# A change to a kernel

A Trainium2 kernel in raw Bass. Each change is traced through the code before it is run; then its result is given, and at the end why.

## The inputs

From the reference program:

~~~python
D_MODEL = 1024
BATCH = 1
SEQ = 256
DEPTH = 2
DEC_BATCH = 1
DEC_SEQ = 64
PAST_LEN = 256
CHUNK = 64
D_MIX = D_MODEL
CONV_DIM = D_MIX // 2
CONV_W = 3
GLA_HEADS = 4
GLA_DV = D_MIX - CONV_DIM
GLA_HEAD_V = GLA_DV // GLA_HEADS
GLA_HEAD_K = GLA_HEAD_V // 2
GLA_QK = GLA_HEADS * GLA_HEAD_K
GATE_RANK = 16
GATE_TEMP = 16.0
D_FF = 3584
N_EXPERTS = 8
TOP_K = 2
N_DENSE = (DEPTH + 1) // 2
N_MOE = DEPTH // 2
ALPHA = (2 * DEPTH) ** 0.25
BETA = (8 * DEPTH) ** -0.25
LN_EPS = 1e-5
IN_COLS = 3 * CONV_DIM + 2 * GLA_QK + 2 * GLA_DV + GATE_RANK
IN_SPLITS = (CONV_DIM, 2 * CONV_DIM, 3 * CONV_DIM, 3 * CONV_DIM + GLA_QK, 3 * CONV_DIM + 2 * GLA_QK,
             3 * CONV_DIM + 2 * GLA_QK + GLA_DV, 3 * CONV_DIM + 2 * GLA_QK + 2 * GLA_DV)
kernel_name = "hymba_conv_gla_deepnorm_stream_step"
_drawn_inputs = setup_inputs
def setup_inputs(seed: int = 0) -> dict:
    key = jax.random.key(seed)
    ks = jax.random.split(key, 24)
    f32 = jnp.float32
    def nrm(k, shape, scale):
        return jax.random.normal(k, shape, f32) * scale
    return {
        "x_prompt": nrm(ks[0], (BATCH, SEQ, D_MODEL), 1.0),
        "x_sample": nrm(ks[1], (DEC_BATCH, DEC_SEQ, D_MODEL), 1.0),
        "cache_conv": nrm(ks[2], (DEPTH, DEC_BATCH, CONV_W - 1, CONV_DIM), 1.0),
        "state_gla": nrm(ks[3], (DEPTH, DEC_BATCH, GLA_HEADS, GLA_HEAD_K, GLA_HEAD_V), 0.5),
        "ln_mix_g": 1.0 + nrm(ks[4], (DEPTH, D_MODEL), 0.02),
        "ln_mix_b": nrm(ks[5], (DEPTH, D_MODEL), 0.02),
        "w_in": nrm(ks[6], (DEPTH, D_MODEL, IN_COLS), D_MODEL ** -0.5),
        "w_alpha2": nrm(ks[7], (DEPTH, GATE_RANK, GLA_QK), GATE_RANK ** -0.5),
        "b_alpha": nrm(ks[8], (DEPTH, GLA_QK), 0.1),
        "conv_w": nrm(ks[9], (DEPTH, CONV_W, CONV_DIM), CONV_W ** -0.5),
        "gla_norm_g": 1.0 + nrm(ks[10], (DEPTH, GLA_HEAD_V), 0.02),
        "w_out": nrm(ks[11], (DEPTH, D_MIX, D_MODEL), BETA * D_MIX ** -0.5),
        "ln_ffn_g": 1.0 + nrm(ks[12], (DEPTH, D_MODEL), 0.02),
        "ln_ffn_b": nrm(ks[13], (DEPTH, D_MODEL), 0.02),
        "ffn_w_gate": nrm(ks[14], (N_DENSE, D_MODEL, D_FF), D_MODEL ** -0.5),
        "ffn_w_up": nrm(ks[15], (N_DENSE, D_MODEL, D_FF), D_MODEL ** -0.5),
        "ffn_w_down": nrm(ks[16], (N_DENSE, D_FF, D_MODEL), BETA * D_FF ** -0.5),
        "moe_router": nrm(ks[17], (N_MOE, D_MODEL, N_EXPERTS), D_MODEL ** -0.5),
        "moe_w_gate": nrm(ks[18], (N_MOE, N_EXPERTS, D_MODEL, D_FF), D_MODEL ** -0.5),
        "moe_w_up": nrm(ks[19], (N_MOE, N_EXPERTS, D_MODEL, D_FF), D_MODEL ** -0.5),
        "moe_w_down": nrm(ks[20], (N_MOE, N_EXPERTS, D_FF, D_MODEL), BETA * D_FF ** -0.5),
    }
def setup_inputs(seed=0):
    import zlib
    import numpy as np
    out = dict(_drawn_inputs(seed))
    spreads = {}
    factors = {'gla_norm_g': 6.596}
    for name, (base, spread) in spreads.items():
        noise = np.random.default_rng([zlib.crc32(name.encode()), seed]).standard_normal(out[name].shape)
        drawn = base * np.exp(spread * noise) if base else spread * noise
        out[name] = jnp.asarray(drawn.astype(out[name].dtype))
    for name, factor in factors.items():
        out[name] = (out[name] * factor).astype(out[name].dtype)
    return out
~~~

## The kernel

This version passes the check below. Parts that the changes do not touch are left out, as marked.

~~~python
from contextlib import ExitStack
import concourse.bass as bass
from concourse import mybir
F32 = mybir.dt.float32
F32R = mybir.dt.float32r
I32 = mybir.dt.int32
ALU = mybir.AluOpType
ACT = mybir.ActivationFunctionType
AXX = mybir.AxisListType.X
P = 128
UNIT = 2048
RAW = 6
# ... lines 13 to 16 left out
def hybrid_stream_step(nc, x_prompt, x_sample, cache_conv, state_gla, ln_mix_g, ln_mix_b, w_in, w_alpha2,
# ... lines 18 to 20 left out
    DEPTH, D, IN_COLS = w_in.shape
    SEQ, DEC = x_prompt.shape[1], x_sample.shape[1]
    T = SEQ + DEC
    _, _, HEADS, DK, DV = state_gla.shape
    CONV_W, CONV = conv_w.shape[1:]
    RANK = w_alpha2.shape[1]
    F = ffn_w_gate.shape[2]
    E = moe_router.shape[2]
    ALPHA = (2 * DEPTH) ** 0.25
    GATE_TEMP = 16.0
    CHUNK = 64
    KT = D // P
    TT = -(-T // P)
    TOK = [min(P, T - P * t) for t in range(TT)]
    NCH = T // CHUNK
    LAST = SEQ // CHUNK
    PAIRS = HEADS * DK // P
    VT = HEADS * DV // P
    CT = CONV // P
    FC = F // 512
# ... lines 41 to 49 left out
    TQ, TK, TV, TG = 0, 2, 4, 8
# ... lines 51 to 53 left out
    U_OUT = [12, 70]
# ... lines 55 to 83 left out
    PAIR, FINAL = pair_steps(False), pair_steps(True)
# ... lines 85 to 91 left out
    with ctx:
        def sb(name, shape, dt=F32):
            return ctx.enter_context(nc.sbuf_tensor(name, shape, dt))
        def sem(name):
            return ctx.enter_context(nc.semaphore(name))
        raw = sb("raw", [P, RAW * UNIT])
        whi = sb("whi", [P, SPLIT * UNIT], F32R)
        wlo = sb("wlo", [P, SPLIT * UNIT], F32R)
# ... lines 100 to 106 stand in the diff
        lower_e = sb("lower_e", [P, E, E])
        keep = sb("keep", [P, T])
        causal = sb("causal", [P, P], I32)
        cst = sb("cst", [P, 2])
        N_PRM = 4 * DEPTH * KT + DEPTH * PAIRS + DEPTH * CONV_W * CT + DEPTH + DEPTH * (CONV_W - 1) * CT
        prm = sb("prm", [P, N_PRM])
        LRC = 2 * RANK
# ... lines 114 to 120 stand in the diff
        sq_sum = u_mem[:, 3 * T:4 * T]
        more_no = sb("more_no", [P, ROOM, SRC])
        exp_no = sb("exp_no", [P, SRC])
        item_no = sb("item_no", [P, SLOTS])
        rstd = sb("rstd", [P, T])
# ... lines 126 to 138 left out
        proj = sbm("proj", [P, 24, T])
# ... lines 140 to 181 left out
        xt_hi = sbx(rows_a, "xt_hi", [P, TT, D], F32R)
        xt_lo = sbx(rows_a, "xt_lo", [P, TT, D], F32R)
# ... lines 184 to 187 left out
        acc_hi = sbl("acc_hi", [P, TT, D], F32R)
        acc_lo = sbl("acc_lo", [P, TT, D], F32R)
        acc_s = ExitStack()
        acc = sbx(acc_s, "acc", [P, TT, D])
# ... lines 192 to 203 left out
        pick = sbl("pick", [P, TT, 2, P], F32R)
        gT_hi = sbl("gT_hi", [P, TT * P], F32R)
        gT_lo = sbl("gT_lo", [P, TT * P], F32R)
        ident_r = sbl("ident_r", [P, P], F32R)
# ... lines 208 to 241 left out
        ys_sum = sbl("ys_sum", [P, 1])
# ... lines 243 to 249 left out
        ps = [ctx.enter_context(nc.psum_tensor(f"ps{b}", [P, 512], F32)) for b in range(8)]
        raw_landed = [sem(f"raw_landed{r}") for r in range(RAW)]
        hi_ready, lo_ready, unit_used = sem("hi_ready"), sem("lo_ready"), sem("unit_used")
        prm_landed, small_landed, state_landed, half_landed = (sem(n) for n in (
            "prm_landed", "small_landed", "state_landed", "half_landed"))
        x_landed = [sem(f"x_landed{t}") for t in range(TT)]
        const_step, const_ready = sem("const_step"), sem("const_ready")
        lr_split = sem("lr_split")
        prm_turned, prm_ready, x_turned = sem("prm_turned"), sem("prm_ready"), sem("x_turned")
        x_ready, xh_ready, xl_ready = sem("x_ready"), sem("xh_ready"), sem("xl_ready")
        tile_done = sem("tile_done")
        summed, sq_summed, squared, mean_done, msq_done, mean_sq, var_step, ln_var, rstd_ready, centered, scaled = (
            sem(n) for n in ("summed", "sq_summed", "squared", "mean_done", "msq_done", "mean_sq", "var_step", "ln_var",
                             "rstd_ready", "centered", "scaled"))
        by_layer = lambda name: [sem(f"{name}{l}") for l in range(DEPTH)]
# ... lines 265 to 269 left out
            "ds_done", "st_step", "o_done", "o_read", "o_sq", "ms_done", "ms_act", "og_step"))
        silu_done, cv_step, y_conv, rows_ready, rows_turned, rowsT_ready, yh_ready, yl_ready, r_ready = (
# ... lines 272 to 278 stand in the diff
        pick_ready, xg_hi_ready, gb_landed = sem("pick_ready"), sem("xg_hi_ready"), sem("gb_landed")
        job_done, job_read, m_silu, m_hid, hT_hi_ready = (sem(n) for n in (
            "job_done", "job_read", "m_silu", "m_hid", "hT_hi_ready"))
        ys_ready, ys_done, ys_hi_ready, ys_lo_ready = (sem(n) for n in (
            "ys_ready", "ys_done", "ys_hi_ready", "ys_lo_ready"))
        y_parked, last_parked, rows_known, acc_ready, combined, acc_hi_ready, acc_lo_ready = (sem(n) for n in (
            "y_parked", "last_parked", "rows_known", "acc_ready", "combined", "acc_hi_ready",
            "acc_lo_ready"))
        y_fetched = [[sem(f"y_fetched{m}_{t}") for t in range(TT)] for m in range(2)]
        gT_hi_ready = sem("gT_hi_ready")
        r_tok, sum_ready, mean_tok, mean_ready, sq_tok, ln_tok, rs_ready, z_ready = (sem(n) for n in (
            "r_tok", "sum_ready", "mean_tok", "mean_ready", "sq_tok", "ln_tok", "rs_ready", "z_ready"))
        y_ready, y_stored, stored = sem("y_ready"), sem("y_stored"), sem("stored")
# ... lines 292 to 300 left out
        LAYER_STORES = 2 + 2 * PAIRS
        GD_Q, GD_KD = 7, 8
# ... lines 303 to 309 stand in the diff
        SMALL_LOADS = 4
        GATHERS = KT // 2
        OUT_BANKS = [(0, 1), (2, 3), (6, 7)]
# ... lines 313 to 327 left out
        def _(sp):
            def load(n, src, a, i=None, per=0):
                if n >= RAW:
                    sp.wait_ge(lo_ready, upto(2 * (n - RAW + 1), i, 2 * per))
                sp.dma_start(slot(raw, n, RAW, a), src).then_inc(raw_landed[n % RAW], 16)
# ... lines 333 to 341 left out
            def parameters():
                row = 0
                for v, rows_of in ((ln_mix_g, "l (k p) -> (l k) p"), (ln_mix_b, "l (k p) -> (l k) p"),
# ... lines 345 to 347 left out
                    src = v if v is gla_norm_g else v.rearrange(rows_of, p=P)
                    sp.dma_start(prow[row:row + src.shape[0], :], src).then_inc(prm_landed, 16)
                    row += src.shape[0]
                sp.dma_start(w_lr[:], w_in[:, :, AL:AL + RANK].rearrange("l (k p) r -> p l k r", p=P)
                              ).then_inc(small_landed, 16)
# ... lines 353 to 359 stand in the diff
                        sp.dma_start(given[:, l, h, :], state_gla[l, 0, 2 * h:2 * h + 2].rearrange(
                            "a k v -> (a k) v")).then_inc(state_landed, 16)
            for t in range(TT):
                src = x_prompt[0, P * t:P * t + P, :] if t < TT - 1 else x_sample[0]
                sp.dma_start(x_in[0:TOK[t], t, :], src).then_inc(x_landed[t], 16)
            for h, landed in enumerate((half_landed, raw_landed[0])):
                k = slice(KT // 2 * h, KT // 2 * h + KT // 2)
                src = w_in[0, P * k.start:P * k.stop, IN_UNITS[0]:IN_UNITS[0] + 256]
                sp.dma_start(slot(raw, 0, RAW, KT)[:, k, :], src.rearrange("(k p) c -> p k c", p=P)).then_inc(landed, 16)
# ... lines 369 to 393 left out
            sp.wait_ge(xt_done, 2 * TT)
            for a, v in enumerate((ln_ffn_g, ln_ffn_b)):
                sp.dma_start(gb_rows[:, a, :], v[DEPTH - 1:DEPTH, :].to_broadcast([P, D])).then_inc(gb_landed, 16)
            sp.wait_ge(ctl_ready, 1)
# ... lines 398 to 404 left out
            for t in range(TT):
                for half in range(2):
                    cols = slice(D // 2 * half, D // 2 * half + D // 2)
                    sp.wait_ge(y_ready, 2 * t + half + 1)
                    dst = y_prompt[0, P * t:P * t + P, cols] if t < TT - 1 else y_sample[0, :, cols]
                    sp.dma_start(dst, y_out[0:TOK[t], t, cols]).then_inc(y_stored, 16)
            sp.wait_ge(y_stored, 16 * 2 * TT)
        @block.gpsimd
        def _(pool):
            done = 0
            def const(ins):
                nonlocal done
                done += 1
                ins.then_inc(const_step, 1)
                pool.wait_ge(const_step, done)
            const(pool.memset(ident[:], 0.0))
# ... lines 421 to 427 stand in the diff
            const(pool.memset(keep[:], 1.0))
            const(pool.memset(keep[:].rearrange("p (c t) -> p c t", t=CHUNK)[:, :, 0:1], 0.0))
            const(pool.affine_select(out=before[:], in_=ones[:], compare_op=ALU.is_gt, fill=0.0, base=0,
                                     pattern=[[1, P]], channel_multiplier=-1))
            const(pool.memset(lower_e[:], 1.0))
            const(pool.affine_select(out=lower_e[:], in_=lower_e[:], compare_op=ALU.is_gt, fill=0.0, base=0,
                                     pattern=[[1, E], [-1, E]], channel_multiplier=0))
            const(pool.iota(more_no[:], pattern=[[1, ROOM], [0, SRC]], base=0, channel_multiplier=0,
# ... lines 436 to 448 left out
            def add_bias(stage, o_b, scale):
                for k in range(KT):
                    pool.wait_ge(xl_ready, KT * (stage + 1) + k + 1)
                    at = o_b + KT * (stage // 2) + k
                    pool.tensor_scalar(x[:, k, :], x[:, k, :], prm[:, at:at + 1], scale, ALU.add, ALU.mult
                                       ).then_inc(x_ready, 1)
            def store(dst, src):
                pool.dma_start(dst, src).then_inc(stored, 16)
            for l in range(DEPTH):
# ... lines 458 to 465 left out
                if l == 0:
                    add_bias(0, o_mix_b, ALPHA)
                    fill = STATIC * P
# ... lines 469 to 474 stand in the diff
            def park(i, a, parked):
                pool.wait_ge(ys_ready, upto(2 * a + 3, i, 4))
                row = pool.snap(i * (2 * P) + a * P)
                pool.dma_start(y_park[bass.ds(row, P), :], ys[:]).then_inc(parked, 16)
            def fetch(m, y):
                for t in range(TT):
                    n = TOK[t]
# ... lines 482 to 497 left out
        def _(pe):
# ... lines 499 to 504 left out
            def two_tiles(n, wait_input, order=range(KT), hi=None, lo=None):
                for j, k in enumerate(order):
                    wait_input(j)
                    for half in range(2):
                        cols = slice(P * half, P * half + P)
# ... lines 510 to 518 left out
            def by_tile(n, a, half, hi=x_hi, lo=x_lo):
                cols = slice(P * half, P * half + P)
                return [(slot(whi, n, SPLIT, a)[:, k, cols], slot(wlo, n, SPLIT, a)[:, k, cols],
                         hi(k), lo(k)) for k in range(KT)]
            def keep_busy(n, bank=ps[7]):
                for _ in range(n):
                    pe.matmul(bank[:, 0:P], mean_d[:], mean_d[:], start=True, stop=True)
# ... lines 526 to 538 left out
            for k in range(X_EARLY, KT):
                pe.wait_ge(x_ready, k - X_EARLY + 1)
# ... lines 541 to 544 left out
            def first_input(j):
# ... lines 546 to 548 left out
                if j == X_EARLY:
                    pe.wait_ge(prm_landed, 16 * 8)
                    pe.wait_ge(const_ready, 1)
                    pe.wait_ge(x_ready, X_EARLY)
# ... lines 553 to 561 stand in the diff
                pe.matmul(ps[4][:, 0:T], mean_d[:], x[:, KT - 1, :], start=False, stop=True).then_inc(mean_done, 1)
                pe.wait_ge(squared, KT * (stage + 1))
                pe.matmul(ps[5][:, 0:T], mean_d[:], sq[:, (KT - 1) % 3, :], start=True, stop=False)
                pe.wait_ge(sq_summed, (KT - 1) * (stage + 1))
                pe.matmul(ps[5][:, 0:T], mean_d[:], sq_sum, start=False, stop=True).then_inc(msq_done, 1)
                keep_busy(BUSY["norm"], idle)
            def mixer(l):
# ... lines 569 to 573 left out
                def turn_kv():
# ... lines 575 to 582 left out
                    pe.wait_ge(proj_ready[l], TV + VT)
# ... lines 584 to 623 left out
                def outputs():
# ... lines 625 to 630 left out
                    for c in range(1, NCH):
                        cols = slice(CHUNK * c, CHUNK * c + CHUNK)
                        for h in range(HEADS):
                            r = slice(DK * (h % 2), DK * (h % 2) + DK)
                            s = given[r, l, h // 2, :] if c == LAST else state[r, h // 2, c, :]
                            mm = pe.matmul(ps[4 + h][:, cols], s, proj[r, TQ + h // 2, cols],
                                           start=False, stop=c == NCH - 1)
                            if c == NCH - 1:
                                mm.then_inc(o_done[l], 1)
# ... lines 640 to 652 stand in the diff
                    at = (l * KT + k) * LRC
                    pe.matmul(ps[4][:, 0:T], w_split[:, at:at + P], xh[:, k, :], start=k == 0, stop=False)
                    mm = pe.matmul(ps[4][:, 0:T], w_split[:, at:at + P], xl[:, k, :], start=False, stop=k == KT - 1)
# ... lines 656 to 658 left out
                for u in range(1, 12):
                    n = U_IN[l] + u
                    pe.wait_ge(lo_ready, 2 * (n + 1))
                    for half in range(2):
# ... lines 663 to 665 left out
                        mm.then_inc(unit_used, 2) if half else mm.then_inc(tile_done, 1)
                    if u in hooks:
                        hooks[u]()
                for u in range(UNITS_OUT):
# ... lines 670 to 674 left out
                    for half in range(2):
# ... lines 676 to 679 left out
                        mm.then_inc(unit_used, 2) if half else mm.then_inc(tile_done, 1)
                pe.wait_ge(rows_ready[l], 1)
                pe.transpose(ps[6][0:2 * (CONV_W - 1) * CT, 0:P], rows[:, :, :, :].rearrange("p a b c -> p (a b c)"),
                             ident[:]).then_inc(rows_turned[l], 1)
                norm(2 * l, lambda: pe.wait_ge(r_ready[l], KT))
            def dense_mixer():
                def chunk(c, last=False):
                    for j in range(4):
                        n, q = U_FFN + j, j // 2
                        pe.wait_ge(lo_ready, upto(2 * (n + 1), c, 2 * PER_CHUNK))
                        if j == 0:
                            pe.wait_ge(d_added, upto(4 + 2, c, 8))
                            two_tiles(n, lambda k: pe.wait_ge(xl_ready, KT + k + 1))
                            continue
                        for half in range(2):
                            bank = 2 * (j % 2) + half
                            if q == 0:
                                pe.wait_ge(d_added, upto(4 + bank + 1, c, 8))
# ... lines 698 to 700 left out
                            mm.then_inc(unit_used, 2) if half else mm.then_inc(tile_done, 1)
                    n = U_FFN + 4
                    pe.wait_ge(lo_ready, upto(2 * (n + 1), c, 2 * PER_CHUNK))
                    pe.wait_ge(d_added, upto(4, c, 8))
# ... lines 705 to 713 left out
                    mm.then_inc(unit_used, 2)
                    n = U_FFN + 5
                    pe.wait_ge(lo_ready, upto(2 * (n + 1), c, 2 * PER_CHUNK))
                    for m in range(4):
# ... lines 718 to 721 left out
                        mm.then_inc(unit_used, 2) if m == 3 else mm.then_inc(tile_done, 1)
                with pe.Fori(0, FC - 1) as c:
# ... lines 724 to 740 stand in the diff
                mm.then_inc(lg_turned, 1)
                keep_busy(BUSY["logits"], ps[0])
# ... lines 743 to 745 left out
                for t in range(1, TT):
                    pe.matmul(ps[1][:, E * t:E * TT], ones[:], sel_by(0, TT - t), start=False, stop=t == TT - 1)
                for t in range(TT):
# ... lines 749 to 754 stand in the diff
                    if g < 2:
                        pe.wait_ge(acc_ready, g + 1)
                    if g >= 2:
                        pe.wait_ge(job_read, g - 1)
                    gather(g, ps[6 + g % 2])
            def gather(g, bank):
                for kk in range(2):
# ... lines 762 to 769 stand in the diff
                unit, job = 0, GATHERS
                for part, c, half in steps:
                    a, fc = c // FC, c % FC
                    if first and (part, c, half) == ("gate", 1, 0):
                        pe.wait_ge(acc_ready, 2 * TT)
                    if part in ("gate", "up"):
                        n = U_MOE + unit
                        unit += 1
# ... lines 778 to 781 left out
                        bank = ps[2 * (c % 2) + (part == "up")]
                        for j in range(4):
# ... lines 784 to 791 left out
                            if j % 2:
                                mm.then_inc(unit_used, 1)
# ... lines 794 to 800 left out
                    elif part == "down":
# ... lines 802 to 807 left out
                        for j in range(2):
# ... lines 809 to 817 left out
                            mm.then_inc(unit_used, 1)
                    else:
                        bank = ps[6 + job % 2]
# ... lines 821 to 828 left out
                        elif part == "GT":
                            pe.wait_ge(rows_known, 2)
                            for t in range(TT):
                                mm = pe.transpose(bank[:, P * t:P * t + TOK[t]], pick_g[0:TOK[t], t, :],
                                                  ident[0:TOK[t], 0:TOK[t]])
                            mm.then_inc(job_done, 1)
                        else:
                            if c == 0:
                                pe.wait_ge(pick_ready, upto(2, i, 1))
                            gather(c, bank)
# ... lines 839 to 849 stand in the diff
                    if d:
                        kept(2)
                    for k in range(4):
                        for hT, ws in ((hT_hi, (whi, wlo)), (hT_lo, (whi,))):
                            for w in ws:
                                mm = pe.matmul(ps[4 + d][:], hT[:, (PC - 1) % 2, k, :],
                                               slot(w, n + k // 2, SPLIT, 2)[:, k % 2, cols],
                                               start=False, stop=k == 3 and hT is hT_lo)
# ... lines 858 to 864 stand in the diff
                pe.wait_ge(ys_lo_ready, 1)
                for t in range(TT):
# ... lines 867 to 875 stand in the diff
                    newest(1, t)
            turned = {}
# ... lines 878 to 881 left out
            pair(0, PAIR, first=True)
# ... lines 883 to 890 left out
        def _(act):
            def round_unit(n, i=None, per=0):
                act.wait_ge(raw_landed[n % RAW], upto(16 * (n // RAW + 1), i, 16 * (per // RAW)))
                if n < U_MOE:
                    if n >= SPLIT:
                        act.wait_ge(unit_used, upto(2 * (n - SPLIT + 1), i, 2 * per))
                    act.activation(flat(whi, n, SPLIT), flat(raw, n, RAW), ACT.Copy).then_inc(hi_ready, 2)
                    return
                for h in range(2):
                    act.wait_ge(unit_used, upto(2 * (n - SPLIT) + h + 1, i, 2 * per))
                    act.activation(part(whi, n, SPLIT, h), part(raw, n, RAW, h), ACT.Copy).then_inc(hi_ready, 1)
# ... lines 902 to 904 left out
            for k in range(KT):
                act.wait_ge(x_turned, k + 1)
                act.activation(xh[:, k, :], ps[X_BANK[k]][:, 0:T], ACT.Copy).then_inc(xh_ready, 1)
# ... lines 908 to 928 left out
            def norm(stage, o_b, split):
# ... lines 930 to 938 left out
                if split:
                    for k in range(KT):
                        act.wait_ge(scaled, KT * stage + k + 1)
                        act.activation(xh[:, k, :], x[:, k, :], ACT.Identity,
                                       bias=per_column(o_b, KT * (stage // 2) + k)).then_inc(xh_ready, 1)
# ... lines 944 to 950 left out
            def mixer(l):
# ... lines 952 to 954 left out
                def z():
                    for h in range(PAIRS):
                        act.wait_ge(z_done[l], h + 1)
                        act.activation(ga[:, h, :], ps[5 + h][:, 0:T], ACT.Identity,
                                       bias=per_column(o_ba, PAIRS * l + h)).then_inc(gate_act[l], 1)
                def softplus():
                    act.wait_ge(gate_dve[l], 1)
                    act.activation(gc, gc, ACT.Exp, scale=-1.0).then_inc(gate_act[l], 1)
                    act.wait_ge(gate_act[l], 3)
                    act.activation(gc, gc, ACT.Ln, bias=cst[:, 1:2]).then_inc(gate_act[l], 1)
                def exps():
                    act.wait_ge(gate_dve[l], 4)
                    act.activation(ga[:], gb, ACT.Exp, scale=1.0 / GATE_TEMP).then_inc(gate_act[l], 1)
                    act.activation(gc, gb, ACT.Exp, scale=-1.0 / GATE_TEMP).then_inc(gate_act[l], 1)
                def exp_rest():
                    act.wait_ge(gate_dve[l], 7)
                    act.activation(gc, gc, ACT.Exp, scale=1.0 / GATE_TEMP).then_inc(gate_act[l], 1)
                def read_v():
                    for t in range(2):
                        act.wait_ge(v_turned[l], t + 1)
                        act.activation(v_tok[:, t, :], ps[6 + t][:], ACT.Copy).then_inc(v_read[l], 1)
                def read_v_sample():
                    act.wait_ge(v_turned[l], 3)
                    act.activation(v_tok[0:DEC, TT - 1, :], ps[6][0:DEC, :], ACT.Copy).then_inc(v_read[l], 1)
                def silu():
                    act.wait_ge(proj_ready[l], TG + VT)
                    act.activation(proj[:, TG:TG + VT, :], proj[:, TG:TG + VT, :], ACT.Silu).then_inc(silu_done[l], 1)
                def squares():
                    act.preload_act_table_set(LOG_EXP)
                    act.wait_ge(o_done[l], HEADS)
                    for h in range(HEADS):
                        act.wait_ge(o_read[l], h + 1)
                        act.activation(proj[:, h, :], og[:, h, :], ACT.Square).then_inc(o_sq[l], 1)
# ... lines 988 to 994 stand in the diff
                        act.activation(proj[:, TV + h, :], proj[:, TV + h, :], ACT.Exp, scale=-0.5
                                       ).then_inc(ms_act[l], 1)
                def round_y(order):
                    def run():
                        for k in order:
# ... lines 1000 to 1003 left out
                            act.activation(y_hi(k), og_tile(k), ACT.Copy).then_inc(yh_ready[l], 1)
# ... lines 1005 to 1008 left out
                for u in range(12):
# ... lines 1010 to 1012 left out
                    for half in range(2):
                        if half:
                            act.wait_ge(unit_used, 2 * (n + 1))
# ... lines 1016 to 1033 left out
            def dense_mixer():
                def chunk(c, last=False):
# ... lines 1036 to 1061 left out
            def router():
                def kept(n):
# ... lines 1064 to 1066 left out
                    act.activation(acc[0:TOK[t], t, 512 * half:512 * half + 512], ps[XT_BANK[j]][0:TOK[t], :], ACT.Copy,
                                   scale=ALPHA).then_inc(acc_ready, 1)
# ... lines 1069 to 1083 left out
                act.activation(ident_r[:], ident[:], ACT.Copy).then_inc(ys_ready, 1)
# ... lines 1085 to 1087 left out
            def pair(i, steps, first=False):
                last = steps is FINAL
                unit, job = 0, GATHERS
                for part, c, half in steps:
                    if part in ("gate", "up", "down"):
                        n = U_MOE + unit
                        unit += 1
                        if not (first and unit == 1) and (not last or unit + AHEAD <= PER_PAIR):
                            round_unit(n + AHEAD, i, PER_PAIR)
                        if part == "gate" and half:
                            act.wait_ge(unit_used, upto(2 * (n + 1), i, 2 * PER_PAIR))
                            act.wait_ge(m_hid, upto(max(0, c - 1) + 1, i, PC))
                            act.activation(sg[:, c % 2, :], ps[2 * (c % 2)][:], ACT.Silu).then_inc(m_silu, 1)
                            if last and c == PC - 1:
                                act.preload_act_table_set(LOG_EXP)
# ... lines 1103 to 1109 stand in the diff
                                for d in range(2):
                                    act.wait_ge(ys_done, d + 1)
                                    act.activation(ys_hi[:, 512 * d:512 * d + 512], ps[4 + d][:], ACT.Copy,
                                                   accum_out=ys_sums[:, d:d + 1]).then_inc(ys_hi_ready, 1)
                                continue
                            act.wait_ge(unit_used, upto(2 * (n + 1), i, 2 * PER_PAIR))
# ... lines 1116 to 1120 left out
                    bank = ps[6 + job % 2]
# ... lines 1122 to 1126 left out
                    elif part == "GT":
                        act.activation(gT_hi[:, 0:T], bank[:, 0:T], ACT.Copy).then_inc(gT_hi_ready, 1)
                    else:
                        hi_of_pair(c, bank)
            def final_norm():
                act.wait_ge(mean_ready, 1)
                for t in range(TT):
                    n = TOK[t]
                    for d in range(2):
                        act.wait_ge(r_tok, TT * d + t + 1)
                        act.activation(hm[0:n, d, :], ps[OUT_BANKS[t][d]][0:n, :], ACT.Square,
                                       bias=neg_mean[0:n, t:t + 1], accum_out=sq_sums[0:n, t, d:d + 1]).then_inc(sq_tok, 1)
                    act.wait_ge(sq_tok, 3 * t + 2)
                    act.activation(eps_1[0:n, t:t + 1], sq_sums[0:n, t, 1:2], ACT.Identity, bias=cst[0:n, 0:1],
                                   scale=1.0 / D).then_inc(sq_tok, 1)
                    act.wait_ge(sq_tok, 3 * t + 3)
                    act.activation(rs_tok[0:n, t:t + 1], sq_sums[0:n, t, 0:1], ACT.Ln, bias=eps_1[0:n, t:t + 1],
                                   scale=1.0 / D).then_inc(ln_tok, 1)
# ... lines 1145 to 1160 left out
        def _(dve):
# ... lines 1162 to 1216 left out
            def norm(stage, o_g, o_b, split):
# ... lines 1218 to 1246 left out
            def mixer(l):
# ... lines 1248 to 1288 left out
                def state_chain():
# ... lines 1290 to 1302 left out
                    for c in range(1, LAST):
                        dve.wait_ge(st_step[l], done)
                        for h in range(PAIRS):
                            at = (c // 2) * 256 + DV * h
                            last = CHUNK * c + CHUNK - 1
# ... lines 1308 to 1400 left out
                for u in range(UNITS_OUT):
                    n = U_OUT[l] + u
                    rest_unit(n + AHEAD)
                    for half in range(2):
                        m = 2 * u + half
                        if half:
# ... lines 1407 to 1412 stand in the diff
                        add_to_sums(2 * l, m)
                        if m:
                            add_to_squares(2 * l, m - 1)
                dve.wait_ge(r_ready[l], KT)
                norm(2 * l, o_mix_g, o_mix_b, l == 0)
            def dense_mixer():
                def chunk(c, last=False):
                    for j in range(PER_CHUNK):
# ... lines 1421 to 1423 left out
                        if j in (1, 3):
                            dve.wait_ge(d_hl, upto(2 * q, c, 4))
                            for half in range(2):
                                dve.wait_ge(d_silu, upto(2 * q + half + 1, c, 4))
                                if half:
                                    dve.wait_ge(unit_used, upto(2 * (n + 1), c, 2 * PER_CHUNK))
# ... lines 1430 to 1433 left out
                            for half in range(2):
                                dve.wait_ge(d_hh, upto(2 * q + half + 1, c, 4))
                                dve.tensor_tensor(hl[:, 2 * q + half, :], hid[:, half, :],
                                                  hh[:, 2 * q + half, :].bitcast(F32), ALU.subtract).then_inc(d_hl, 1)
                        elif j >= 4:
                            for m in range(4):
                                if m == 3 or j == 4 and not last:
                                    dve.wait_ge(unit_used, upto(2 * (n + 1), c, 2 * PER_CHUNK))
                                else:
                                    dve.wait_ge(tile_done, upto(TD_FFN + 4 + m + 1 + (3 if last and j == 5 else 0), c, TD_CHUNK))
# ... lines 1444 to 1459 left out
            def router():
                n = 0
                def xt_rest(first, end):
                    for m in range(first, end):
# ... lines 1464 to 1466 left out
                        cols = slice(512 * half, 512 * half + 512)
# ... lines 1468 to 1633 left out
            def pair(i, steps, step, first=False):
                last = steps is FINAL
                unit, job, turns = 0, GATHERS, 0
                for part, c, half in steps:
                    if part in ("gate", "up", "down"):
# ... lines 1639 to 1642 left out
                        if part == "up" and half:
                            dve.wait_ge(unit_used, upto(2 * (n + 1), i, 2 * PER_PAIR))
# ... lines 1645 to 1650 left out
                            if not last and c == 9:
                                make_pick(i + 1 if isinstance(i, int) else dve.snap(i + 1))
                            if last:
                                if 3 <= c < 3 + TT:
                                    combine(0, y_1, c - 3)
                                elif 9 <= c < 9 + TT:
                                    combine(1, y_2, c - 9)
# ... lines 1658 to 1665 stand in the diff
                    job += 1
                    if part == "T":
                        turns += 1
                        dve.wait_ge(hT_hi_ready, upto(turns, i, PC))
                        dve.tensor_tensor(hT_lo[:, c % 2, :, :].rearrange("p f s -> p (f s)"), bank[:],
                                          hT_hi[:, c % 2, :, :].rearrange("p f s -> p (f s)").bitcast(F32), ALU.subtract
# ... lines 1672 to 1679 left out
            def final_norm():
# ... lines 1681 to 1687 left out
                dve.tensor_reduce(ys_sum[:], ys_sums[:], AXX, ALU.add).then_inc(sum_ready, 1)
# ... lines 1689 to 1750 left out
~~~

## The check

Each version is built for the chip and then run in the instruction-level simulator with its race detector on. The run must end, and the outputs must be finite and agree with the reference within bounds. A version can fail by a data race, a semaphore race, a deadlock, NaN or inf, wrong values, a read of memory that it has not written, or a refusal by the build. The simulator fills memory that was never written with NaN and refuses most reads of bytes that still belong to an earlier tile. The race detector takes semaphore waits and drains, with what follows from them, as order. Queue order serves between TensorE's matmuls and transposes, except in the row-tile case below; on another engine it does not order a compute instruction's write after an earlier compute instruction's read, whatever the distance. It also counts as data races, when nothing orders them, two engines on one PSUM bank and 32-partition quadrant, reads included; two matmuls from different row tiles of one tiling mode into one bank and quadrant; and two Pool instructions in which different Q7 cores both read or both write the same 16 partitions, the cores being counted from each operand's start partition. A wait on an engine's compute instruction covers its earlier compute instructions. Most reads of SBUF or PSUM bytes last written under another tensor's name are refused, padding included.

## Change 1, to the kernel above

~~~diff
--- before.py
+++ after.py
@@ -100,7 +100,6 @@
         x = sb("x", [P, KT, T])
         ident = sb("ident", [P, P])
         mean_d = sb("mean_d", [P, P])
-        mean_v = sb("mean_v", [P, P])
         ones = sb("ones", [P, P])
         before = sb("before", [P, P])
         slot_no = sb("slot_no", [P, P])
@@ -114,7 +113,8 @@
         w_split = sb("w_split", [P, DEPTH * KT * LRC + P - LRC], F32R)
         w_parts = w_split[:, 0:DEPTH * KT * LRC].rearrange("p (l k c) -> p l k c", l=DEPTH, k=KT)
         w_a2 = sb("w_a2", [LRC, DEPTH, HEADS * DK])
-        w_rt = sb("w_rt", [P, KT, E])
+        w_wide = sb("w_wide", [P, KT * E + P - E])
+        w_rt = w_wide[:, 0:KT * E].rearrange("p (k e) -> p k e", e=E)
         u_mem = sb("u_mem", [P, CT * (T + 2 * (CONV_W - 1))])
         u_ext = u_mem[:, :].rearrange("p (t c) -> p t c", t=CT)
         sq = u_mem[:, 0:3 * T].rearrange("p (t c) -> p t c", t=3)
@@ -272,7 +272,7 @@
             by_layer(n) for n in ("silu_done", "cv_step", "y_conv", "rows_ready", "rows_turned", "rowsT_ready",
                                   "yh_ready", "yl_ready", "r_ready"))
         d_silu, d_hid, d_hh, d_hl, d_added = (sem(n) for n in ("d_silu", "d_hid", "d_hh", "d_hl", "d_added"))
-        lg_turned = sem("lg_turned")
+        lg_turned, cleared = sem("lg_turned"), sem("cleared")
         lg_done, xt_done, xth_ready, xtl_ready, rt_step, rt_exp, pos_done, ctl_ready = (sem(n) for n in (
             "lg_done", "xt_done", "xth_ready", "xtl_ready", "rt_step", "rt_exp", "pos_done",
             "ctl_ready"))
@@ -303,7 +303,7 @@
         TD_IN, TD_OUT = [0, 68], [12, 80]
         TD_FFN, TD_CHUNK = 16, 7
         UNITS_OUT = 4
-        BUSY = {"x lands": 5, "x tile": 2, "first unit": 5, "norm": 19, "last chunk": 8, "logits": 9, "first gather": 5}
+        BUSY = {"x lands": 5, "x tile": 2, "first unit": 5, "norm": 19, "logits": 9, "first gather": 5}
         RT_LOGITS, RT_SEL, RT_DIFF = 2, 11, 23
         XT_ORDER = [0, 2, 4, 1, 3, 5]
         XT_BANK = {0: 6, 2: 7, 4: 3, 1: 4, 3: 5, 5: 2}
@@ -353,7 +353,7 @@
                 for part in range(2):
                     sp.dma_start(w_a2[RANK * part:RANK * part + RANK, :, :], w_alpha2.rearrange("l r c -> r l c")
                                  ).then_inc(small_landed, 16)
-                sp.dma_start(w_rt[:], moe_router[0].rearrange("(k p) e -> p k e", p=P)).then_inc(small_landed, 16)
+                sp.dma_start(w_rt, moe_router[0].rearrange("(k p) e -> p k e", p=P)).then_inc(small_landed, 16)
             def given_states():
                 for l in range(DEPTH):
                     for h in range(PAIRS):
@@ -421,7 +421,7 @@
             const(pool.affine_select(out=ident[:], in_=ident[:], compare_op=ALU.not_equal, fill=1.0, base=0,
                                      pattern=[[-1, P]], channel_multiplier=1))
             const(pool.memset(mean_d[:], 1.0 / D))
-            const(pool.memset(mean_v[:], 1.0 / DV))
+            const(pool.memset(w_wide[:, KT * E:], 0.0))
             const(pool.memset(ones[:], 1.0))
             const(pool.memset(cst[:, 0:1], LN_EPS))
             const(pool.memset(cst[:, 1:2], 1.0))
@@ -469,6 +469,13 @@
                     pool.dma_start(y_park[fill:SLOTS * P, :], ffn_w_down[0, 0:SLOTS * P - fill, :]
                                    ).then_inc(y_parked, 16)
                     add_bias(1, o_ffn_b, 1.0)
+            pool.wait_ge(unit_used, 2 * (U_OUT[1] + UNITS_OUT))
+            for n, rows_of in enumerate((xt_hi[TOK[2]:P, 2, :].bitcast(F32), xt_lo[TOK[2]:P, 2, :].bitcast(F32),
+                                         acc[TOK[2]:P, 2, :], gT_hi[:, T:TT * P].bitcast(F32),
+                                         gT_lo[:, T:TT * P].bitcast(F32))):
+                if n:
+                    pool.wait_ge(cleared, n)
+                pool.memset(rows_of, 0.0).then_inc(cleared, 1)
             pool.wait_ge(y_parked, 16)
             pool.wait_ge(ctl_ready, 1)
             pairs = pool.value_load(ctl[0:1, N_AT:N_AT + 1], min_val=BASE, max_val=BASE + MORE // 2)
@@ -553,9 +560,6 @@
                     pe.transpose(ps[3][:, 0:N_PRM], prow[:, :], ident[0:N_PRM, 0:N_PRM]).then_inc(prm_turned, 1)
             def norm(stage, wait_last):
                 idle = ps[0 if stage == 3 else 7]
-                if stage == 1:
-                    pe.wait_ge(d_added, 8 * FC + KT // 2)
-                    keep_busy(BUSY["last chunk"], idle)
                 pe.wait_ge(summed, (KT - 1) * (stage + 1))
                 pe.matmul(ps[4][:, 0:T], mean_d[:], rstd[:], start=True, stop=False)
                 wait_last()
@@ -640,13 +644,13 @@
                 def mean_squares():
                     for h in range(HEADS):
                         pe.wait_ge(o_sq[l], h + 1)
-                        pe.matmul(ps[4 + h][:, 0:T], mean_v[:], proj[:, h, :], start=True, stop=True
+                        pe.matmul(ps[4 + h][:, 0:T], ones[:], proj[:, h, :], start=True, stop=True
                                   ).then_inc(ms_done[l], 1)
                 hooks = {1: gates, 5: turn_kv, 6: scores, 7: states, 8: outputs, 9: mean_squares}
                 pe.wait_ge(lo_ready, 2 * (U_IN[l] + 1) if l else 1)
                 two_tiles(U_IN[l], (lambda j: pe.wait_ge(xl_ready, KT * 2 * l + j + 1)) if l else first_input)
-                pe.wait_ge(x_ready, KT * (1 + 2 * l))
                 if l == 0:
+                    pe.wait_ge(x_ready, KT)
                     pe.wait_ge(small_landed, 16 * SMALL_LOADS)
                     pe.wait_ge(lr_split, 2)
                 for k in range(KT):
@@ -724,17 +728,21 @@
                     chunk(c)
                 chunk(FC - 1, last=True)
                 norm(1, lambda: pe.wait_ge(d_added, 8 * FC + KT))
+            def turn_rows(k):
+                for t in range(TT):
+                    mm = pe.transpose(ps[XT_BANK[2 * t + k // 4]][0:TOK[t], P * (k % 4):P * (k % 4) + P],
+                                      x[:, k, P * t:P * t + TOK[t]], ident[:])
+                    if k % 4 == 3:
+                        mm.then_inc(xt_done, 1)
             def router():
                 for k in range(KT):
                     pe.wait_ge(x_ready, 3 * KT + k + 1)
-                    mm = pe.matmul(ps[0][0:E, 0:T], w_rt[:, k, :], x[:, k, :], start=k == 0, stop=k == KT - 1)
-                    if k == KT - 1:
-                        mm.then_inc(lg_done, 1)
-                    for t in range(TT):
-                        mm = pe.transpose(ps[XT_BANK[2 * t + k // 4]][0:TOK[t], P * (k % 4):P * (k % 4) + P],
-                                          x[:, k, P * t:P * t + TOK[t]], ident[:])
-                        if k % 4 == 3:
-                            mm.then_inc(xt_done, 1)
+                    mm = pe.matmul(ps[0][:, 0:T], w_wide[:, E * k:E * k + P], x[:, k, :], start=k == 0, stop=k == KT - 1)
+                    if k < KT - 2:
+                        turn_rows(k)
+                mm.then_inc(lg_done, 1)
+                turn_rows(KT - 2)
+                turn_rows(KT - 1)
                 pe.wait_ge(rt_step, RT_LOGITS)
                 for t in range(TT):
                     mm = pe.transpose(ps[1][0:TOK[t], E * t:E * t + E], lgT[:, P * t:P * t + TOK[t]], ident[0:E, 0:E])
@@ -749,6 +757,7 @@
                     mm = pe.matmul(ps[1][:, E * TT:E * TT + E], ones[:], sel_by(t, t + 1), start=t == 0, stop=t == TT - 1)
                 mm.then_inc(pos_done, 1)
                 keep_busy(BUSY["first gather"], ps[0])
+                pe.wait_ge(cleared, 5)
                 pe.wait_ge(pick_ready, 1)
                 for g in range(GATHERS):
                     pe.wait_ge(xtl_ready, TT if g < 2 else 2 * TT)
@@ -762,8 +771,8 @@
                     k = 2 * g + kk
                     for n, xt in enumerate((xt_hi, xt_lo)):
                         for t in range(TT):
-                            mm = pe.matmul(bank[:, 2 * P * kk:2 * P * kk + 2 * P], xt[0:TOK[t], t, P * k:P * k + P],
-                                           pick[0:TOK[t], t, :, :].rearrange("p a s -> p (a s)"),
+                            mm = pe.matmul(bank[:, 2 * P * kk:2 * P * kk + 2 * P], xt[:, t, P * k:P * k + P],
+                                           pick[:, t, :, :].rearrange("p a s -> p (a s)"),
                                            start=n == 0 and t == 0, stop=n == 1 and t == TT - 1)
                 mm.then_inc(job_done, 1)
             def pair(i, steps, first=False):
@@ -839,11 +848,10 @@
             HALVES = [slice(512 * d, 512 * d + 512) for d in range(2)]
             def kept(t):
                 pe.wait_ge(acc_lo_ready, t + 1)
-                n = TOK[t]
                 for d, cols in enumerate(HALVES):
-                    out = ps[OUT_BANKS[t][d]][0:n, :]
-                    pe.matmul(out, ident_r[0:n, 0:n], acc_hi[0:n, t, cols], start=True, stop=False)
-                    pe.matmul(out, ident_r[0:n, 0:n], acc_lo[0:n, t, cols], start=False, stop=False)
+                    out = ps[OUT_BANKS[t][d]][:]
+                    pe.matmul(out, ident_r[:], acc_hi[:, t, cols], start=True, stop=False)
+                    pe.matmul(out, ident_r[:], acc_lo[:, t, cols], start=False, stop=False)
             def last_down(i, n):
                 pe.wait_ge(lo_ready, upto(2 * (n + 2), i, 2 * PER_PAIR))
                 for d, cols in enumerate(HALVES):
@@ -858,7 +866,7 @@
                     mm.then_inc(ys_done, 1)
             def combine():
                 def newest(d, t):
-                    out, tokens = ps[OUT_BANKS[t][d]][0:TOK[t], :], slice(P * t, P * t + TOK[t])
+                    out, tokens = ps[OUT_BANKS[t][d]][:], slice(P * t, P * t + P)
                     pe.matmul(out, gT_hi[:, tokens], ys_hi[:, HALVES[d]], start=False, stop=False)
                     pe.matmul(out, gT_lo[:, tokens], ys_hi[:, HALVES[d]], start=False, stop=False)
                     pe.matmul(out, gT_hi[:, tokens], ys_lo[:, HALVES[d]], start=False, stop=True).then_inc(r_tok, 1)
@@ -867,9 +875,9 @@
                     newest(0, t)
                 pe.wait_ge(sum_ready, 1)
                 for t in range(TT):
-                    tokens = slice(P * t, P * t + TOK[t])
-                    pe.matmul(ps[4][0:TOK[t], t:t + 1], gT_hi[:, tokens].bitcast(F32), ys_sum[:], start=True, stop=False)
-                    mm = pe.matmul(ps[4][0:TOK[t], t:t + 1], gT_lo[:, tokens].bitcast(F32), ys_sum[:], start=False, stop=True)
+                    tokens = slice(P * t, P * t + P)
+                    pe.matmul(ps[4][:, t:t + 1], gT_hi[:, tokens].bitcast(F32), ys_sum[:], start=True, stop=False)
+                    mm = pe.matmul(ps[4][:, t:t + 1], gT_lo[:, tokens].bitcast(F32), ys_sum[:], start=False, stop=True)
                 mm.then_inc(mean_tok, 1)
                 pe.wait_ge(ys_lo_ready, 2)
                 for t in range(TT):
@@ -988,7 +996,7 @@
                 def rms():
                     for h in range(HEADS):
                         act.wait_ge(ms_done[l], h + 1)
-                        act.activation(proj[:, TV + h, :], ps[4 + h][:, 0:T], ACT.Ln, bias=cst[:, 0:1]
+                        act.activation(proj[:, TV + h, :], ps[4 + h][:, 0:T], ACT.Ln, bias=cst[:, 0:1], scale=1.0 / DV
                                        ).then_inc(ms_act[l], 1)
                     for h in range(HEADS):
                         act.wait_ge(ms_act[l], h + 1)
@@ -1103,7 +1111,7 @@
                         if last and part == "up" and half and c >= PC - TT:
                             t = c - (PC - TT)
                             act.wait_ge(combined, TT + t + 1)
-                            act.activation(acc_hi[0:TOK[t], t, :], acc[0:TOK[t], t, :], ACT.Copy).then_inc(acc_hi_ready, 1)
+                            act.activation(acc_hi[:, t, :], acc[:, t, :], ACT.Copy).then_inc(acc_hi_ready, 1)
                         if part == "down" and half and c % FC == FC - 1:
                             a = c // FC
                             if last and a:
@@ -1407,6 +1415,8 @@
                             dve.wait_ge(unit_used, 2 * (n + 1))
                         else:
                             dve.wait_ge(tile_done, TD_OUT[l] + u + 1)
+                        if l:
+                            dve.wait_ge(x_ready, 2 * KT + m + 1)
                         dve.scalar_tensor_tensor(out=x[:, m, :], in0=x[:, m, :], scalar=ALPHA, in1=ps[m % 4][:, 0:T],
                                                  op0=ALU.mult, op1=ALU.add).then_inc(r_ready[l], 1)
                         dve.wait_ge(r_ready[l], m + 1)
@@ -1658,8 +1668,7 @@
                             if last and c >= PC - TT:
                                 t = c - (PC - TT)
                                 dve.wait_ge(acc_hi_ready, t + 1)
-                                dve.tensor_tensor(acc_lo[0:TOK[t], t, :], acc[0:TOK[t], t, :],
-                                                  acc_hi[0:TOK[t], t, :].bitcast(F32), ALU.subtract
+                                dve.tensor_tensor(acc_lo[:, t, :], acc[:, t, :], acc_hi[:, t, :].bitcast(F32), ALU.subtract
                                                   ).then_inc(acc_lo_ready, 1)
                         continue
                     bank = ps[6 + job % 2]
~~~

### Trace

1. The hunks in order.
   - Allocation: `mean_v` goes. `w_rt` becomes a view of `w_wide`, [128, 64+120].
   - Semaphore `cleared` is new, and `BUSY["last chunk"]` goes.
   - The SP load targets the view `w_rt`.
   - Pool: the memset of `mean_v` becomes one of the `w_wide` tail. Five memsets (xt_hi, xt_lo, acc, gT_hi, gT_lo padding) follow `unit_used`.
   - PE `norm`: for stage 1, a `d_added` wait and warm-up matmuls go.
   - PE `mean_squares` uses `ones`, and ACT `Ln` gets `scale=1.0 / DV`.
   - PE `mixer`: the `x_ready` wait remains only for l=0. DVE gains an `x_ready` wait for l=1.
   - PE `router`: the logits become 128 rows in ps[0], the k=6 set of transposes moves after `lg_done`, where the k=7 set already stood, and a `cleared` wait is added.
   - `gather`, `kept`, `newest` and the mean sums use all 128 rows for t=2. ACT `acc_hi` and DVE `acc_lo` do likewise.

2. `w_wide`: KT=8 and E=8, so the view covers columns 0..63 and the memset covers 64..183. `w_wide[:, E*k:E*k+P]` reads 0..127 at k=0, 24..151 at k=3 and 56..183 at k=7, exactly the end. The first E columns are expert weights of tile k, so output rows 0..7 are the logits. The other rows hold finite products of later weights or zero. Is every byte written first? PE waits `const_ready` in `first_input` and `small_landed, 16 * SMALL_LOADS` in layer 0, long before the router. Both writers use the same tensor name, and the ranges are disjoint. Closed.

3. Does the router reordering break the counts? k=0..5 calls `turn_rows(k)` inside the loop, giving three `xt_done` at k=3. Then `turn_rows(6)` and `turn_rows(7)` add three at k=7, for a total of 6 = 2*TT. The bank order is as before. `mm.then_inc(lg_done, 1)` takes the k=7 matmul, because no `turn_rows` result is assigned to the outer `mm`, and k=7 skips the call. All x tiles were waited for by `x_ready >= 32`. Later `keep_busy(..., ps[0])` follows `rt_step` and the logits' read as before. The full-height output clears and sets ps[0] in four quadrants, with start at k=0 only, so accumulation is right.

4. `mean_v`: the sum of squares over the 128 partitions of a head (DV = 512/4 = 128) is scaled in `Ln(scale*in + bias)` = ln(sum/128 + eps). The Trainium skill's ScalarE page gives func(scale * in + bias). That is the same value as before. `ones` was ready at `const_ready`.

5. Removed stage-1 wait: PE now reaches ps[4] and ps[5] of the norm after `summed >= 7*2 = 14`. Is the last chunk's product in banks 4..7 read by then? At unit U_FFN+4, PE waits `d_added, upto(4, c, 8)`, so the first four adds of a chunk free the banks of that unit. The sums of stage 1 take x tiles 0..6 after their residual adds, so `summed` 14 follows adds 0..6, more than the four of the old wait. A wait on DVE covers its earlier instructions. The DVE sum lines for the dense chunk are left out, but the passing code's `wait_last` asks `8 * FC + KT` only for the last tile, which agrees. The later `keep_busy` on ps[7] follows `wait_last`. Closed on the printed counts.

6. Removed `x_ready` wait of l=1. Counts: 8 initial, 8 from `add_bias(0)` making 16, and 8 from `add_bias(1)` making 24. What needed 24? The layer-1 input products read xh and xl, gated by `xl_ready`. x itself is next read and written by DVE's `scalar_tensor_tensor` on `x[:, m, :]`. The new `dve.wait_ge(x_ready, 2 * KT + m + 1)` asks 17 for m=0, 20 for m=3 and 24 for m=7: exactly Pool's increment for tile m. Increments of 25 and up belong to the stage-2 norm, after `r_ready`, so no other increment can meet it. Pool never waits on layer-1 DVE output work before `add_bias(1)`, so no cycle forms.

7. Pool memsets: `unit_used >= 2*(70+4) = 148`, so all output units of layer 1 have been consumed. Are the bytes free? The buffers come from the later allocators (`sbx`, `sbl`) over memory that earlier buffers used. The projection and y operands are finished by then. PE's transpose of `rows` follows the 148th increment, and state stores also read some buffers. Where those lie, and any `stored` wait, is in lines left out. No printed line shows an overlap, so this stays a risk rather than a finding.

8. Do the memsets conflict across Q7 cores? Three start at partition 64, and two at 0. Core 0 therefore serves partitions 64..79 in one and 0..15 in the other. `pool.wait_ge(cleared, n)` orders each after the last. The Pool compute before the first memset is `add_bias(1)`, which starts at partition 0. Is its k=7 done? `unit_used` 148 is posted by PE at the last output unit. Tiles m=6 and 7 reuse banks 2 and 3 (`ps[m % 4]`), so PE needs about `r_ready` 4, which gives `x_ready` 20. Tiles k=4..7 of `add_bias` are then not ordered by this chain alone. The instructions write different bytes (x against xt_hi), and Pool's layer-1 waits (lines 458 to 465) are left out. A conservative count of cores by partition could object if those waits give no order. The distance is the whole layer-1 mixer.

9. Legality of the memsets: F32 views of F32R tensors in SBUF, Pool writing SBUF, zeros exact in either type. 64 partitions starting at 64 are in range. gT columns T..TT*P = 320..383 are inside [P, 384].

10. `gather` now reads `xt[:, 2, ...]` and `pick[:, 2, ...]` on 128 rows. xt padding is zero by `cleared` 5, waited on before the first gather. Who writes pick rows 64..127 of t=2? No memset does, and `make_pick` is left out. The position products already contract `ones` with `sel_by` over 128 partitions and write `ps[1][:, ...]` on all 128 rows, so position data exist for padded rows. A whole-tile pick then writes finite values, and 0 times finite is 0. If the padding was never written, NaN or a refused read would follow, but no printed line says so.

11. `kept(2)` reads acc_hi and acc_lo on 128 rows. ACT copies all of `acc[:, t, :]`, whose padding was cleared on Pool, and DVE's subtract gives zero there. Order: `combined` on DVE descends from gathers that waited on `cleared`. `ident_r[:]` is fully written. Banks 6 and 7 gain quadrants 2 and 3, but the earlier job users had all 128 partitions and their readers were already waited for before `kept(2)`. PE-to-PE order is queue order with full rows.

12. `newest(·, 2)` and the mean sums take gT columns 256..383. Columns 0..319 come from the GT copies, and 320..383 from Pool. The sums write ps[4][:, t], with `start` per column and each group closed before the next, so the bit clearing does no harm. The readers of `OUT_BANKS` and of `neg_mean` take `[0:n]`, so the padded rows reach no output. Closed.

13. Weighing: the counts, ranges and numerics all close. The riskiest accesses are Pool's early write into reused memory, gated by `pool.wait_ge(unit_used, 2 * (U_OUT[1] + UNITS_OUT))`, and the padded pick rows. The position matmuls over `ones[:]` speak for the latter. A Pool data race is the leading alternative, followed by an unwritten read. A pass is forecast.

Verdict before the run: it passes the check (chance of passing: 64 in 100).

### Result

The version passed the check. It also gave the right result on a Trainium2 chip.

## Why change 1 passed

A near version failed with a data race:

~~~text
RaceCondition: Serialization hazard (Pool instruction with Q7 core 0 writing SBUF partitions 64-79 then Pool instruction with Q7 core 4 writing SBUF partitions 64-79): the earlier instruction is Pool instruction #58 and engine Pool is only synchronized with Pool instructions through #49 when the current instruction issues; two Q7 cores both reading, or both writing, the same 16 SBUF partitions at the same time can corrupt data and hang the Pool engine (seen on trn2 hardware). Make the Pool engine wait for the earlier instruction's completion before it issues the current one.
Earlier instruction:
[cut]
~~~

From that version to this one:

~~~diff
--- before.py
+++ after.py
@@ -471,9 +471,10 @@
                     add_bias(1, o_ffn_b, 1.0)
             pool.wait_ge(unit_used, 2 * (U_OUT[1] + UNITS_OUT))
-            pool.memset(xt_hi[TOK[2]:P, 2, :].bitcast(F32), 0.0).then_inc(cleared, 1)
-            pool.memset(xt_lo[TOK[2]:P, 2, :].bitcast(F32), 0.0).then_inc(cleared, 1)
-            pool.memset(acc[TOK[2]:P, 2, :], 0.0).then_inc(cleared, 1)
-            pool.memset(gT_hi[:, T:TT * P].bitcast(F32), 0.0).then_inc(cleared, 1)
-            pool.memset(gT_lo[:, T:TT * P].bitcast(F32), 0.0).then_inc(cleared, 1)
+            for n, rows_of in enumerate((xt_hi[TOK[2]:P, 2, :].bitcast(F32), xt_lo[TOK[2]:P, 2, :].bitcast(F32),
+                                         acc[TOK[2]:P, 2, :], gT_hi[:, T:TT * P].bitcast(F32),
+                                         gT_lo[:, T:TT * P].bitcast(F32))):
+                if n:
+                    pool.wait_ge(cleared, n)
+                pool.memset(rows_of, 0.0).then_inc(cleared, 1)
             pool.wait_ge(y_parked, 16)
             pool.wait_ge(ctl_ready, 1)
~~~

The tightest place is the run of Pool memsets. `TOK[2]` is 64, so the clears of `xt_hi`, `xt_lo` and `acc` start at partition 64 and Q7 core 0 writes 64-79. The clears of `gT_hi` and `gT_lo` start at partition 0, so there core 4 writes 64-79. The bytes are disjoint, yet two cores write the same 16 partitions.

The rule comes from the message and the check: two Pool instructions in which different cores write the same 16 partitions need a completion wait. The GPSIMD page of the Trainium skill agrees that consecutive Pool instructions are not a barrier between cores.

`pool.wait_ge(cleared, n)` before memset n supplies that wait. Each memset adds one, so n reaches 1, 2, 3, 4, and the `gT_hi` clear waits for 3, after the `acc` clear has finished.

The near version had the same five memsets and increments with no waits among them. Its message gives core 0 and then core 4 on 64-79, with Pool synchronized only through #49 while the earlier instruction is #58. The pair is likely a clear starting at 64, perhaps `acc`, followed by `gT_hi`; the message does not name it. The loop with the wait is the only difference.

The trace in hindsight. The forecast was right. Step 8 decided it: it set the starts 64 and 0 side by side and closed the pair with `pool.wait_ge(cleared, n)`. Step 13 named another line, the `unit_used` gate, as the riskiest, although the near run failed at the memset pair.

Steps 5, 7, 8, 10 and 12 rested partly on left-out lines: the stage-1 sums, buffer placement and `stored` waits, the layer-1 Pool waits, `make_pick`, and some output readers. The pass settles for the simulator the doubts on reused bytes, on `add_bias` tiles 4 to 7 before the first clear, and on the padded `pick` rows. It does not show which line orders them. The chip run gave the right result.

To carry over. When Pool memsets with different start partitions are added back to back, count the Q7 cores from each start and require a completion wait wherever different cores write the same 16 partitions, even if the bytes are disjoint.
